# A change to a kernel

A Trainium2 kernel in raw Bass. Each change is traced through the code before it is run; then its result is given, and at the end why.

## The inputs

From the reference program:

~~~python
D_MODEL = 1024
BATCH = 1
SEQ = 256
DEPTH = 2
GMLP_GROUPS = 8
GMLP_GROUP_DIM = 64
GMLP_WIDTH = GMLP_GROUPS * GMLP_GROUP_DIM
CHUNK = 128
MLA_HEADS = 8
QK_NOPE_DIM = 64
QK_ROPE_DIM = 32
V_HEAD_DIM = 64
Q_LORA_RANK = 384
KV_LORA_RANK = 256
QK_HEAD_DIM = QK_NOPE_DIM + QK_ROPE_DIM
MLA_WIDTH = MLA_HEADS * V_HEAD_DIM
ROPE_THETA = 10000.0
Q_BLOCK = 128
IN_SPLITS = (
    GMLP_WIDTH,
    2 * GMLP_WIDTH,
    2 * GMLP_WIDTH + Q_LORA_RANK,
    2 * GMLP_WIDTH + Q_LORA_RANK + KV_LORA_RANK,
    2 * GMLP_WIDTH + Q_LORA_RANK + KV_LORA_RANK + QK_ROPE_DIM,
    2 * GMLP_WIDTH + Q_LORA_RANK + KV_LORA_RANK + QK_ROPE_DIM + D_MODEL,
)
IN_TOTAL = 2 * GMLP_WIDTH + Q_LORA_RANK + KV_LORA_RANK + QK_ROPE_DIM + 2 * D_MODEL
DENSE_FF = 2752
N_EXPERTS = 8
TOP_K = 2
EXPERT_FF = 3584
MOE_BLOCK = 128
N_DENSE = (DEPTH + 1) // 2
N_MOE = DEPTH // 2
EPS = 1e-6
kernel_name = "hybrid_gmlp_mla_moe_block"
_drawn_inputs = setup_inputs
def setup_inputs(seed: int = 0) -> dict:
    key = jax.random.key(seed)
    ks = iter(jax.random.split(key, 32))
    L, D = DEPTH, D_MODEL
    def nrm(shape, scale):
        return jax.random.normal(next(ks), shape, jnp.float32) * scale
    return {
        "x": nrm((BATCH, SEQ, D), 1.0),
        "c": nrm((BATCH, D), 1.0),
        "positions": jnp.broadcast_to(jnp.arange(SEQ, dtype=jnp.int32)[None, :], (BATCH, SEQ)),
        "ada_w": nrm((L, D, 6 * D), D ** -0.5),
        "ada_b": nrm((L, 6 * D), 0.02),
        "norm_mix_pre": 1.0 + nrm((L, D), 0.05),
        "norm_mix_post": 1.0 + nrm((L, D), 0.05),
        "norm_ffn_pre": 1.0 + nrm((L, D), 0.05),
        "norm_ffn_post": 1.0 + nrm((L, D), 0.05),
        "w_in": nrm((L, D, IN_TOTAL), D ** -0.5),
        "gmlp_ln_g": 1.0 + nrm((L, GMLP_WIDTH), 0.05),
        "gmlp_ln_b": nrm((L, GMLP_WIDTH), 0.02),
        "gmlp_ws": nrm((L, GMLP_GROUPS, CHUNK, CHUNK), CHUNK ** -0.5),
        "gmlp_bs": 1.0 + nrm((L, GMLP_GROUPS, CHUNK), 0.02),
        "mla_q_norm": 1.0 + nrm((L, Q_LORA_RANK), 0.05),
        "mla_w_uq": nrm((L, Q_LORA_RANK, MLA_HEADS * QK_HEAD_DIM), Q_LORA_RANK ** -0.5),
        "mla_kv_norm": 1.0 + nrm((L, KV_LORA_RANK), 0.05),
        "mla_w_ukv": nrm((L, KV_LORA_RANK, MLA_HEADS * (QK_NOPE_DIM + V_HEAD_DIM)), KV_LORA_RANK ** -0.5),
        "w_branch_a": nrm((L, GMLP_WIDTH, D), GMLP_WIDTH ** -0.5),
        "w_branch_b": nrm((L, MLA_WIDTH, D), MLA_WIDTH ** -0.5),
        "w_out": nrm((L, D, D), D ** -0.5),
        "ffn_w_gate": nrm((N_DENSE, D, DENSE_FF), D ** -0.5),
        "ffn_w_up": nrm((N_DENSE, D, DENSE_FF), D ** -0.5),
        "ffn_w_down": nrm((N_DENSE, DENSE_FF, D), DENSE_FF ** -0.5),
        "moe_router": nrm((N_MOE, D, N_EXPERTS), D ** -0.5),
        "moe_router_bias": nrm((N_MOE, N_EXPERTS), 0.01),
        "moe_w1": nrm((N_MOE, N_EXPERTS, D, EXPERT_FF), D ** -0.5),
        "moe_w3": nrm((N_MOE, N_EXPERTS, D, EXPERT_FF), D ** -0.5),
        "moe_w2": nrm((N_MOE, N_EXPERTS, EXPERT_FF, D), EXPERT_FF ** -0.5),
    }
def setup_inputs(seed=0):
    import zlib
    import numpy as np
    out = dict(_drawn_inputs(seed))
    spreads = {}
    factors = {'mla_q_norm': 5.888, 'gmlp_ln_b': 2.67}
    for name, (base, spread) in spreads.items():
        noise = np.random.default_rng([zlib.crc32(name.encode()), seed]).standard_normal(out[name].shape)
        drawn = base * np.exp(spread * noise) if base else spread * noise
        out[name] = __import__('jax').numpy.asarray(drawn.astype(out[name].dtype))
    for name, factor in factors.items():
        out[name] = (out[name] * factor).astype(out[name].dtype)
    return out
~~~

## The kernel

This version passes the check below. Parts that the changes do not touch are left out, as marked.

~~~python
from contextlib import ExitStack
import numpy as np
import concourse.bass as bass
from concourse import mybir
P = 128
D = 1024
SEQ = 256
T = SEQ // P
K = D // P
L = 2
GROUPS, GDIM = 8, 64
GW = GROUPS * GDIM
HEADS, NOPE, ROPE, VD = 8, 64, 32, 64
QKD = NOPE + ROPE
QR, KVR = 384, 256
QC, KC = QR // P, KVR // P
LATC = QC + KC
HALF = ROPE // 2
# ... lines 19 to 28 left out
ITEMS = EXPERTS + SPARE
CH = 2048
NRAW, NSPLIT = 7, 3
PER_ITEM = 6 * NG
# ... lines 33 to 38 stand in the diff
i32 = mybir.dt.int32
ALU = mybir.AluOpType
ACT = mybir.ActivationFunctionType
AX = mybir.AxisListType.X
SH_M, SC_M, G_M, SH_F, SC_F, G_F = range(6)
COL_C = 0
COL_ADA = COL_C + K
COL_NORM = COL_ADA + L * 6 * K
# ... lines 47 to 65 left out
def ffn_chunks():
    out = []
    for j in range(FG):
        out += [(f"fg{j}", "w_fg", (0, j), CH), (f"fu{j}", "w_fu", (0, j), CH)]
        if j:
            out.append((f"fd{j - 1}", "w_fd", (0, j - 1), CH))
    return out + [(f"fd{FG - 1}", "w_fd", (0, FG - 1), CH)]
WEIGHTS = mixer_chunks(0) + ffn_chunks() + mixer_chunks(1)
CHUNK = {name: s for s, (name, _, _, _) in enumerate(WEIGHTS)}
# ... lines 75 to 87 stand in the diff
        out.append(("w", s, 0))
    return out
STREAM = stream()
RAW_OF = {(kind, n, q): r for r, (kind, n, q) in enumerate(STREAM)}
# ... lines 92 to 106 stand in the diff
    if kind == "w2":
        c = 6 * (g + 1) + 4 + half
    else:
        c = 6 * g + (0 if kind == "w1" else 2) + half
# ... lines 111 to 123 left out
X_BANKS = [(0, 1, 2, 3)] * 4
# ... lines 125 to 131 left out
def build(nc, A, out):
    with ExitStack() as ctx:
        def sb(name, shape, dt=f32):
            return ctx.enter_context(nc.sbuf_tensor(name, shape, dt))
        def sem(name):
            return ctx.enter_context(nc.semaphore(name))
        raw = sb("raw", [P, NRAW, CH])
        hi = sb("hi", [P, NSPLIT, CH], f32r)
        lo = sb("lo", [P, NSPLIT, CH], f32r)
        x = sb("x_tok", [P, T, D])
        r2 = sb("r2", [P, T * D])
        r3 = sb("r3", [P, T * D])
        r4 = sb("r4", [P, 4 * 512])
        r5 = sb("r5", [P, T * HEADS * VD])
# ... lines 146 to 152 stand in the diff
        cact = sb("silu_c", [P, K])
        AB = sb("scale_shift", [P, 2 * L, 2, K])
        ident = sb("ident", [P, P])
        ones = sb("ones", [P, P])
        before = sb("before", [P, P])
# ... lines 158 to 161 left out
        cosT, sinT = (sb(n, [P, T, HALF]) for n in ("cos", "sin"))
# ... lines 163 to 183 left out
        ps = ctx.enter_context(nc.psum_tensor("ps", [P, 8, 512], f32))
# ... lines 185 to 188 left out
        hf = r3[:, 0:K * SEQ].rearrange("p (k s) -> p k s", k=K)
# ... lines 190 to 192 left out
        pT = r3[:, 0:4 * 512].rearrange("p (u s) -> p u s", u=4)
        lat = r4[:, 0:T * LATC * P].rearrange("p (t d) -> p t d", t=T)
        S = r4[:, :].rearrange("p (u s) -> p u s", u=4)
        v_tok = r5[:, :].rearrange("p (t d) -> p t d", t=T)
        qT = r6[0:QKD, 0:HEADS * SEQ].rearrange("p (h s) -> p h s", h=HEADS)
        kT = r6[0:QKD, HEADS * SEQ:2 * HEADS * SEQ].rearrange("p (h s) -> p h s", h=HEADS)
        ln_g, ln_b = r6[:, HEADS * SEQ:HEADS * SEQ + GW], r6[:, HEADS * SEQ + GW:HEADS * SEQ + 2 * GW]
        o_tok = r6[:, 0:T * GW].rearrange("p (t d) -> p t d", t=T)
# ... lines 201 to 207 stand in the diff
        slots_i, eidx_i = r4[:, 0:P].bitcast(i32), r4[:, P:P + EXPERTS].bitcast(i32)
        tok_i = r4[:, P + EXPERTS:P + EXPERTS + T].bitcast(i32)
        ang = r4[:, 2 * P:2 * P + T * HALF].rearrange("p (t d) -> p t d", t=T)
        hs = [(r2 if g == NG - 1 else r3)[:, at:at + GRP] for g in range(NG)
              for at in [0 if g == NG - 1 else 1024 + GRP * (g % 2)]]
        def col(at, n=1):
            return cols[:, at:at + n]
        consts_in, small_in = sem("consts_in"), sem("small_in")
        x_in = sem("x_in")
        raw_full = [sem(f"raw_full{i}") for i in range(NRAW)]
        hi_done = sem("hi_done")
        raw_done = sem("raw_done")
# ... lines 220 to 227 stand in the diff
        hf_ready, hth_ready, ht_ready = sem("hf_ready"), sem("hth_ready"), sem("ht_ready")
        lat_copied, vu_done, lat_ready, latT_full = (sem(n) for n in ("lat_copied", "vu_done", "lat_ready", "latT_full"))
        latTh_ready, latT_ready = sem("latTh_ready"), sem("latT_ready")
        attn_copied, qk_ready, k_full = sem("attn_copied"), sem("qk_ready"), sem("k_full")
        qT_full, kT_full, qT_copied, kT_copied = (sem(n) for n in ("qT_full", "kT_full", "qT_copied", "kT_copied"))
        vn_ready, z_full, uz_ready = sem("vn_ready"), sem("z_full"), sem("uz_ready")
        sc_full, s_ready, nmx_ready, p_ready = (sem(n) for n in ("sc_full", "s_ready", "nmx_ready", "p_ready"))
        pT_full, pT_copied, o_full, o_ready = (sem(n) for n in ("pT_full", "pT_copied", "o_full", "o_ready"))
        brT_full, brTh_ready, brT_ready = sem("brT_full"), sem("brTh_ready"), sem("brT_ready")
        sig_done, mg_done, mth_ready, mt_ready = (sem(n) for n in ("sig_done", "mg_done", "mth_ready", "mt_ready"))
        y_full, x_done, sum_ready = sem("y_full"), sem("x_done"), sem("sum_ready")
        silu_done, hb_done, hbh_ready, hb_ready = (sem(n) for n in ("silu_done", "hb_done", "hbh_ready", "hb_ready"))
        router_full, ex_in, ex_done, sel_ready, count_full, pos_ready, gates_ready, route_ready = (
            sem(n) for n in ("router_full", "ex_in", "ex_done", "sel_ready", "count_full", "pos_ready", "gates_ready",
                             "route_ready"))
        m_pos, m_gath, m_xf, m_xh, m_x = (sem(n) for n in ("m_pos", "m_gath", "m_xf", "m_xh", "m_x"))
        m_gt, m_gtc, m_silu, m_hb, m_t, m_hh, m_h = (sem(n) for n in ("m_gt", "m_gtc", "m_silu", "m_hb", "m_t", "m_hh", "m_h"))
        m_yc, m_sc, m_acc = sem("m_yc"), sem("m_sc"), sem("m_acc")
        xn_ready, xn_out, y_zero = sem("xn_ready"), sem("xn_out"), sem("y_zero")
        first_hot, idx_full, idx_ready = sem("first_hot"), sem("idx_full"), sem("idx_ready")
        rows_in, rows_out, y_in = sem("rows_in"), sem("rows_out"), sem("y_in")
        out_done = sem("out_done")
        v_step, v_loop, v_rows = sem("v_step"), sem("v_loop"), sem("v_rows")
        p_step = sem("p_step")
        block = ctx.enter_context(nc.Block())
# ... lines 253 to 269 stand in the diff
                    sp.wait_ge(raw_done, i * PER_ITEM + (NR + c - NRAW + 1))
                    e = expert - 1 if before_ else expert
                    src = A["moe_" + kind]
                    src = src[e, g, half] if isinstance(e, int) else \
                        src[bass.ds(e, 1), g, half, :, :].rearrange("e p n -> p (e n)")
                    slot = (NR + c) % NRAW
                    sp.dma_start(raw[:, slot, :], src).then_inc(raw_full[slot], 16)
# ... lines 277 to 280 left out
            sp.wait_ge(route_ready, 1)
# ... lines 282 to 287 left out
            for t in range(T):
                sp.wait_ge(x_done, 2 * L * T - T + 1 + t)
                sp.dma_start(out[0, t * P:(t + 1) * P, :], x[:, t, :]).then_inc(out_done, 16)
            sp.wait_ge(out_done, 16 * T)
        @block.gpsimd
        def _(pool):
            pool.dma_start(pos_i[:, :], A["positions"]).then_inc(small_in, 16)
            pool.dma_start(rb[:, :], A["router_bias"].to_broadcast([P, EXPERTS])).then_inc(small_in, 16)
            def load_ws(l):
                pool.dma_start(r7[:, :], A["ws"][l]).then_inc(ws_in, 16)
            def load_ln(l):
                pool.dma_start(ln_g, A["ln_g"][l:l + 1].to_broadcast([P, GW])).then_inc(ln_in, 16)
                pool.dma_start(ln_b, A["ln_b"][l:l + 1].to_broadcast([P, GW])).then_inc(ln_in, 16)
            def load_post(dst, name, l, s):
                pool.dma_start(dst[:, :], A[name][l:l + 1].to_broadcast([P, D])).then_inc(s, 16)
# ... lines 303 to 307 left out
            pool.memset(ident[:, :], 0.0).then_inc(p_step, 1)
            pool.memset(ones[:, :], 1.0).then_inc(p_step, 1)
# ... lines 310 to 322 left out
            pool.affine_select(out=ident[:, :], in_=ident[:, :], compare_op=ALU.not_equal, fill=1.0, base=0,
                               pattern=[[-1, P]], channel_multiplier=1).then_inc(pool_setup, 1)
            pool.affine_select(out=before[:, :], in_=before[:, :], compare_op=ALU.is_gt, fill=0.0, base=0,
                               pattern=[[1, P]], channel_multiplier=-1).then_inc(pool_setup, 1)
            pool.affine_select(out=mask[:, P:2 * P], in_=mask[:, P:2 * P], compare_op=ALU.is_ge, fill=NEG, base=0,
                               pattern=[[-1, P]], channel_multiplier=1).then_inc(pool_setup, 1)
            pool.affine_select(out=lt_mask[:, :, :], in_=lt_mask[:, :, :], compare_op=ALU.is_gt, fill=0.0, base=0,
                               pattern=[[1, EXPERTS], [-1, EXPERTS]], channel_multiplier=0).then_inc(pool_setup, 1)
            pool.tensor_copy(slots[:, :], slots_i).then_inc(pool_setup, 1)
            pool.tensor_copy(eidx[:, :], eidx_i).then_inc(pool_setup, 1)
            def link(ins):
                steps[0] += 1
                ins.then_inc(p_step, 1)
                pool.wait_ge(p_step, steps[0])
# ... lines 337 to 363 left out
            m.then_inc(ang_ready, 1)
            pool.wait_ge(raw_done, RAW_OF["ada", 1, 3])
# ... lines 366 to 380 left out
            pool.memset(r6[:, 0:T * D], 0.0).then_inc(y_zero, 1)
            pool.wait_ge(y_zero, 1)
            pool.dma_start(rows_y[0:SEQ].rearrange("(t p) d -> p t d", p=P), y_exp).then_inc(rows_out, 16)
# ... lines 384 to 386 left out
            for i in range(EXPERTS):
                if i + 1 < EXPERTS:
# ... lines 389 to 393 left out
                    pool.indirect_dma_start(out=rows_y, out_offset=bass.IndirectOffsetOnAxis(ap=sidx[:, i % 2:i % 2 + 1], axis=0),
                                            in_=r5[:, :], in_offset=None, compute_op=ALU.add).then_inc(rows_out, 16)
            pool.wait_ge(rows_out, 16 * EXPERTS)
            pool.dma_start(y_exp, rows_y[0:SEQ].rearrange("(t p) d -> p t d", p=P)).then_inc(y_in, 16)
        @block.scalar
        def _(act):
            done = [0]
            def hi_part(s):
                r = RAW_OF["w", s, 0]
                e = WEIGHTS[s][3]
                act.wait_ge(raw_full[r % NRAW], 16 * (r // NRAW + 1))
                if s >= NSPLIT:
                    act.wait_ge(used, s - NSPLIT + 1)
                act.activation(hi[:, s % NSPLIT, 0:e], raw[:, r % NRAW, 0:e], ACT.Copy).then_inc(hi_done, 1)
            def upto(name, ahead=2):
                while done[0] < min(CHUNK[name] + ahead + 1, NW):
                    hi_part(done[0])
                    done[0] += 1
            def need(name):
                act.wait_ge(used, CHUNK[name] + 1)
            def item_hi(i, lo_c, hi_c):
                for c in range(lo_c, hi_c):
                    slot, s = (NR + c) % NRAW, (NW + c) % NSPLIT
                    act.wait_ge(raw_full[slot], i * (16 * PER_ITEM // NRAW) + 16 * ((NR + c) // NRAW + 1))
                    act.wait_ge(used, i * PER_ITEM + (NW + c - NSPLIT + 1))
                    act.activation(hi[:, s, :], raw[:, slot, :], ACT.Copy).then_inc(hi_done, 1)
            roots, xs = [0], [0]
            def root(n, at=0):
                roots[0] += 1
                act.wait_ge(var_ready, roots[0])
                act.activation(rstd[:, at:at + n], ms[:, at:at + n], ACT.Sqrt).then_inc(rstd_ready, 1)
            def square(src, t, at):
                act.activation(scratch[:, t, :].rearrange("p (c s) -> p c s", c=2), src, ACT.Square, scale=D ** -0.5,
                               accum_out=ms[:, at:at + 1]).then_inc(sq_done, 1)
# ... lines 428 to 434 left out
            def y_norm(n, name):
                for t in range(T):
                    if t == 0:
                        act.wait_ge(y_full, n + 1)
                    else:
# ... lines 440 to 467 stand in the diff
                    act.activation(lat[:, t, QR:QR + KVR], ps[:, bank, 0:KVR], ACT.Copy)
                    act.activation(qk[:, t, HEADS, NOPE:QKD], ps[:, bank, KVR:KVR + ROPE], ACT.Copy).then_inc(lat_copied, 1)
                root(2 * T)
                upto(f"m{l}.v1")
# ... lines 472 to 474 left out
                for kk in range(LATC):
                    act.wait_ge(latT_full, 3 * l + kk // 2 + 1)
                    at = COL_QN + l * QC + kk if kk < QC else COL_KVN + l * KC + kk - QC
                    act.activation(bTh[:, kk, :], ps[:, [5, 6, 0][kk // 2], (kk % 2) * SEQ:(kk % 2 + 1) * SEQ],
                                   ACT.Identity, scale=col(at)).then_inc(latTh_ready, 1)
# ... lines 480 to 506 left out
                def exps(u):
                    heads, keys = (4, P) if u < 2 else (2, SEQ)
                    act.wait_ge(nmx_ready, 6 * l + UNIT_AT[u] + 1)
                    for h in range(heads):
                        m = act.activation(S[:, u % 4, h * keys:(h + 1) * keys], S[:, u % 4, h * keys:(h + 1) * keys],
                                           ACT.Exp, bias=nmx[:, u, h:h + 1], scale=QKD ** -0.5,
                                           accum_out=psum_p[:, u, h:h + 1])
# ... lines 514 to 561 left out
            def ffn():
                h_hi(1)
                for j in range(FG):
# ... lines 565 to 570 left out
                    for i in (2 * j, 2 * j + 1):
# ... lines 572 to 574 left out
                        act.activation(bTh[:, i % K, :], r4[:, (i % 4) * SEQ:(i % 4 + 1) * SEQ], ACT.Copy).then_inc(hbh_ready, 1)
# ... lines 576 to 587 left out
            def gather_hi(i, par, h):
                act.wait_ge(m_xf, i * 2 + h + 1)
                act.activation(hTh[:, 4 * h:4 * h + 4, par * P:(par + 1) * P],
                               r3[:, 512 * h:512 * h + 512].rearrange("p (k s) -> p k s", k=4), ACT.Copy).then_inc(m_xh, 1)
# ... lines 592 to 594 left out
            def copy_y(i, last):
                act.wait_ge(used, i * PER_ITEM + (NW + last + 1))
                act.activation(r5[:, :].rearrange("p (c s) -> p c s", c=2), ps[:, 4:6, :], ACT.Copy).then_inc(m_yc, 1)
            def weighted_y(i, par, last):
                act.wait_ge(used, i * PER_ITEM + (NW + last + 1))
# ... lines 600 to 602 left out
            def item(i, par, first, ahead):
# ... lines 604 to 612 left out
                for g in range(NG):
# ... lines 614 to 618 left out
                    act.wait_ge(used, i * PER_ITEM + (NW + c + 1))
                    act.activation(hs[g], ps[:, g % 2, :], ACT.Silu).then_inc(m_silu, 1)
# ... lines 621 to 624 left out
                    if g == 3 and not ahead:
                        act.wait_ge(m_gt, i - (EXPERTS - 2))
                        act.activation(r4[:, 512:512 + SEQ], ps[:, 7, 0:SEQ], ACT.Copy).then_inc(m_gtc, 1)
# ... lines 628 to 655 left out
        def _(dve):
            steps = [0]
            def link(ins):
                steps[0] += 1
# ... lines 660 to 710 stand in the diff
                dve.tensor_tensor(lo[:, s % NSPLIT, 0:e], raw[:, r % NRAW, 0:e], hi[:, s % NSPLIT, 0:e].bitcast(f32),
                                  ALU.subtract).then_inc(raw_done, 1)
            def upto(name, ahead=2):
                while done[0] < min(CHUNK[name] + ahead + 1, NW):
                    s = done[0]
                    for a, (_, _, at) in enumerate(ADA_AT, len(ADA_FIRST)):
                        if at <= s < at + 4:
                            ada_quarter(a, s - at)
                    lo_part(s)
                    for a, half, _, use in SUMS:
                        if use == s:
                            ada_use(a, half)
                    done[0] += 1
            roots = [0]
            def root(n):
# ... lines 726 to 728 left out
                dve.wait_ge(rstd_ready, roots[0])
            def mean_square(src, scratch, at, width):
                return dve.scalar_tensor_tensor(scratch, src, 1.0 / width, src, ALU.mult, ALU.mult, accum_out=ms[:, at:at + 1])
            def item_lo(i, lo_c, hi_c):
                for c in range(lo_c, hi_c):
                    slot, s = (NR + c) % NRAW, (NW + c) % NSPLIT
                    dve.wait_ge(hi_done, i * PER_ITEM + (NW + c + 1))
                    dve.tensor_tensor(lo[:, s, :], raw[:, slot, :], hi[:, s, :].bitcast(f32), ALU.subtract).then_inc(raw_done, 1)
            squares = [0]
            def inverse(at):
                squares[0] += 1
                dve.wait_ge(sq_done, squares[0])
                link(dve.tensor_scalar(ms[:, at:at + 1], ms[:, at:at + 1], EPS, None, ALU.add))
                dve.reciprocal(ms[:, at:at + 1], ms[:, at:at + 1]).then_inc(var_ready, 1)
# ... lines 743 to 764 stand in the diff
                    link(dve.tensor_tensor(y_sb[:, t, :].rearrange("p (c s) -> p c s", c=2), y[t],
                                           gate[:, :].rearrange("p (c s) -> p c s", c=2), ALU.mult))
                    if t and following:
                        dve.wait_ge(rstd_ready, roots[0])
                        inverse(T)
                        residual(n, t)
                        dve.wait_ge(rstd_ready, roots[0])
                        diagonal(0)
                        inverse(T + 1)
                        dve.wait_ge(rstd_ready, roots[0])
                        diagonal(1)
                    else:
                        dve.wait_ge(rstd_ready, roots[0])
                        residual(n, t)
            def residual(n, t):
                dve.scalar_tensor_tensor(x[:, t, :], y_sb[:, t, :], rstd[:, t:t + 1], x[:, t, :], ALU.mult, ALU.add).then_inc(x_done, 1)
                dve.wait_ge(x_done, T * n + t + 1)
# ... lines 782 to 803 stand in the diff
                    mean_square(lat[:, t, 0:QR], r6[:, t * QR:(t + 1) * QR], t, QR)
                for t in range(T):
                    m = mean_square(lat[:, t, QR:], r6[:, T * QR + t * KVR:T * QR + (t + 1) * KVR], T + t, KVR)
# ... lines 807 to 813 left out
                for kk in range(LATC):
                    dve.wait_ge(latTh_ready, LATC * l + min(kk - kk % 2 + 2, LATC))
                    at = COL_QN + l * QC + kk if kk < QC else COL_KVN + l * KC + kk - QC
                    dve.scalar_tensor_tensor(bTl[:, kk, :], ps[:, [5, 6, 0][kk // 2], (kk % 2) * SEQ:(kk % 2 + 1) * SEQ],
                                             col(at), bTh[:, kk, :].bitcast(f32), ALU.mult, ALU.subtract).then_inc(latT_ready, 1)
# ... lines 819 to 840 left out
                dve.wait_ge(rope_ready, 1)
# ... lines 842 to 868 left out
                def soft(u):
# ... lines 870 to 876 left out
                    dve.tensor_tensor(sv, ps[:, S_BANK[u], :].rearrange("p (h s) -> p h s", h=heads), mb, ALU.add).then_inc(s_ready, 1)
# ... lines 878 to 880 left out
                def scale_o(t):
                    dve.wait_ge(p_ready, 6 * l + (4, 6)[t])
                    if t == 0:
                        src, dst = psum_p[:, 0:2, 0:4], rinv[:, 0, :].rearrange("p (a b) -> p a b", a=2)
                    else:
                        src, dst = psum_p[:, 2:6, 0:2], rinv[:, 1, :].rearrange("p (a b) -> p a b", a=4)
# ... lines 887 to 984 left out
            def gates():
# ... lines 986 to 1055 left out
            def gathered_lo(i, par, h):
                dve.wait_ge(m_xh, i * 2 + h + 1)
                at = slice(par * P, (par + 1) * P)
                dve.tensor_tensor(hTl[:, 4 * h:4 * h + 4, at], r3[:, 512 * h:512 * h + 512].rearrange("p (k s) -> p k s", k=4),
                                  hTh[:, 4 * h:4 * h + 4, at].bitcast(f32), ALU.subtract).then_inc(m_x, 1)
            def hidden(i, g, first):
                a = hs[g]
                dve.wait_ge(m_silu, i * NG + g + 1)
                dve.wait_ge(used, i * PER_ITEM + (NW + spot("w3", g, 1, first) + 1))
                dve.tensor_tensor(a, a, ps[:, 2 + g % 2, :], ALU.mult).then_inc(m_hb, 1)
            def hidden_lo(i, g):
                dve.wait_ge(m_hh, i * NG + g + 1)
                dve.tensor_tensor(bTl[:, 0:4, 0:P], ps[:, 6, :].rearrange("p (c s) -> p c s", c=4),
                                  bTh[:, 0:4, 0:P].bitcast(f32), ALU.subtract).then_inc(m_h, 1)
            def add_y(i, q, bank=7):
# ... lines 1071 to 1076 left out
                dve.tensor_tensor(ya, ya, ps[:, bank, :], ALU.add).then_inc(m_acc, 1)
# ... lines 1078 to 1137 left out
                        item(i, 0, True, False)
                        drain(i)
            dve.memset(small[:, 1:2], 0.0).then_inc(sum_ready, 1)
# ... lines 1141 to 1168 stand in the diff
                return hi[:, s % NSPLIT, :], lo[:, s % NSPLIT, :]
            def finish(name, m):
# ... lines 1171 to 1177 stand in the diff
                    for k in range(K):
                        m = pe.matmul(ps[:, X_BANKS[n][k // 2], (k % 2) * SEQ + t * P:(k % 2) * SEQ + (t + 1) * P],
                                      x[:, t, k * P:(k + 1) * P], diag[:, t, :], start=True, stop=True)
                        if t == T - 1 and k % 2:
                            m.then_inc(xt_full, 1)
            def by_token(name, l, width, banks):
                for h in range(2):
                    wh, wl = chunk(f"m{l}.{name}{h}")
                    for t in range(T):
                        for kk in range(4):
                            k = 4 * h + kk
                            if name == "cq" and t == 0 and k % 2 == 0:
                                pe.wait_ge(ht_ready, 8 * l + k // 2 + 1)
                            w = slice(kk * width, (kk + 1) * width)
# ... lines 1192 to 1203 stand in the diff
                pe.wait_ge(lat_ready, l + 1)
                for kk in range(LATC):
                    for t in range(T):
                        m = pe.transpose(ps[:, [5, 6, 0][kk // 2], (kk % 2) * SEQ + t * P:(kk % 2) * SEQ + (t + 1) * P],
                                         lat[:, t, kk * P:(kk + 1) * P], ident[:, :])
# ... lines 1209 to 1294 left out
                def turn_branch(i):
                    t, src = i % T, (u_g, o_tok)[i // T]
# ... lines 1297 to 1301 left out
                def gate(name, m_):
# ... lines 1303 to 1373 left out
            def ffn():
# ... lines 1375 to 1388 left out
                for j in range(FG):
                    for half, name in enumerate((f"fg{j}", f"fu{j}")):
                        wh, wl = chunk(name)
                        for m_ in range(2):
# ... lines 1393 to 1395 left out
                            for k in range(K):
                                if i == 0 and half == 0 and k % 2 == 0:
                                    pe.wait_ge(ht_ready, 4 + k // 2 + 1)
                                w = slice(k * 2 * P + m_ * P, k * 2 * P + (m_ + 1) * P)
                                m = three(ps[:, i % 3, half * SEQ:(half + 1) * SEQ], wh[:, w], wl[:, w], hTh[:, k, :], hTl[:, k, :],
                                          k == 0, k == K - 1)
                        finish(name, m)
                    if j:
                        down(j - 1)
                down(FG - 1)
            mixer(0)
# ... lines 1407 to 1413 stand in the diff
                for t in range(T):
                    m = pe.matmul(ps[:, R_BANK[t], 0:EXPERTS], hf[:, k, t * P:(t + 1) * P],
                                  col(COL_WR + k * EXPERTS, EXPERTS), start=(k == 0), stop=(k == K - 1))
                    if k == K - 1:
# ... lines 1418 to 1444 left out
            def item(i, par, first, ahead):
                def part(c):
                    pe.wait_ge(raw_done, i * PER_ITEM + (NR + c + 1))
# ... lines 1448 to 1460 left out
                if first:
# ... lines 1462 to 1464 left out
                    if ahead:
                        pe.wait_ge(pos_ready, 1)
                        pe.wait_ge(ht_ready, 16)
# ... lines 1468 to 1508 left out
            def down(i, g, c0):
                pe.wait_ge(m_h, i * NG + g + 1)
                for half in range(2):
                    n = c0 + half
                    pe.wait_ge(raw_done, i * PER_ITEM + (NR + n + 1))
# ... lines 1514 to 1547 left out
def rows_of(w, kc, tiles=None):
    *lead, k, n = w.shape
    w = w.reshape(*lead, k // (kc * P), kc, P, n)
    return np.ascontiguousarray(np.swapaxes(w, -3, -2)).reshape(*lead, k // (kc * P), P, kc * n)
# ... lines 1552 to 1555 left out
def channels(v):
    return np.moveaxis(v.reshape(*v.shape[:-1], v.shape[-1] // P, P), -1, 0).reshape(P, -1)
def lay_out(i):
    w_in = i["w_in"]
    u, v, cq, kr, ga, gb = np.split(w_in, np.cumsum([GW, GW, QR, KVR + ROPE, D]), axis=-1)
    ukv = i["mla_w_ukv"].reshape(L, KVR, HEADS, NOPE + VD)
    ukv = np.concatenate([ukv[..., :NOPE].reshape(L, KVR, -1), ukv[..., NOPE:].reshape(L, KVR, -1)], -1)
    cut = (FT - 1) * P
# ... lines 1564 to 1570 stand in the diff
        channels(i["c"]), channels(i["ada_b"]),
        channels(np.stack([i["norm_mix_pre"], i["norm_ffn_pre"]], 1)),
        channels(i["mla_q_norm"]), channels(i["mla_kv_norm"]),
        i["gmlp_bs"].transpose(2, 0, 1).reshape(P, -1),
        i["moe_router"][0].reshape(K, P, EXPERTS).transpose(1, 0, 2).reshape(P, -1)], 1)
    return {
# ... lines 1577 to 1583 stand in the diff
        "w_fg": cols_of(wide(i["ffn_w_gate"]), 2 * P), "w_fu": cols_of(wide(i["ffn_w_up"]), 2 * P), "w_fd": rows_of(fd, 2),
        "moe_w1": up(i["moe_w1"]), "moe_w3": up(i["moe_w3"]),
        "moe_w2": rows_of(i["moe_w2"][0], 2).reshape(EXPERTS, NG, 2, P, CH),
# ... lines 1587 to 1600 left out
~~~

## The check

Each version is built for the chip and then run in the instruction-level simulator with its race detector on. The run must end, and the outputs must be finite and agree with the reference within bounds. A version can fail by a data race, a semaphore race, a deadlock, NaN or inf, wrong values, a read of memory that it has not written, or a refusal by the build. The simulator fills memory that was never written with NaN and refuses most reads of bytes that still belong to an earlier tile. The race detector takes semaphore waits and drains, with what follows from them, as order. Queue order serves between TensorE's matmuls and transposes, except in the row-tile case below; on another engine it does not order a compute instruction's write after an earlier compute instruction's read, whatever the distance. It also counts as data races, when nothing orders them, two engines on one PSUM bank and 32-partition quadrant, reads included; two matmuls from different row tiles of one tiling mode into one bank and quadrant; and two Pool instructions in which different Q7 cores both read or both write the same 16 partitions, the cores being counted from each operand's start partition. A wait on an engine's compute instruction covers its earlier compute instructions. Most reads of SBUF or PSUM bytes last written under another tensor's name are refused, padding included.

## Change 1, to the kernel above

~~~diff
--- before.py
+++ after.py
@@ -33,6 +33,7 @@
 EPS = 1e-6
 NEG = -1.0e30
 LAG_SUM, LAG_USE = 3, 6
+FIRST_W = 2
 SETUP = 10 + SPARE + HALF
 f32 = mybir.dt.float32
 f32r = mybir.dt.float32r
@@ -75,13 +76,17 @@
 NW = len(WEIGHTS)
 M0, F0, M1 = 0, len(mixer_chunks(0)), len(mixer_chunks(0)) + len(ffn_chunks())
 ADA_FIRST = [(0, SH_M), (0, SC_M)]
-ADA_AT = [(0, SH_F, M0 + 2), (0, SC_F, M0 + 13), (0, G_M, M0 + 18),
+ADA_AT = [(0, SH_F, M0 + 8), (0, SC_F, M0 + 13), (0, G_M, M0 + 18),
           (1, SH_M, F0), (1, SC_M, F0 + 6), (0, G_F, F0 + 12), (1, G_M, F0 + 21),
           (1, SH_F, M1), (1, SC_F, M1 + 13), (1, G_F, M1 + 18)]
 ADA = ADA_FIRST + [(l, v) for l, v, _ in ADA_AT]
 def stream():
-    out = [("ada", a, q) for a in range(len(ADA_FIRST)) for q in range(4)]
-    for s in range(NW):
+    out = []
+    for q in range(4):
+        if q >= 2:
+            out.append(("w", q - 2, 0))
+        out += [("ada", 0, q), ("ada", 1, q)]
+    for s in range(FIRST_W, NW):
         for a, (_, _, at) in enumerate(ADA_AT):
             if at <= s < at + 4:
                 out.append(("ada", len(ADA_FIRST) + a, s - at))
@@ -92,15 +97,11 @@
 NR = len(STREAM)
 def ada_sums():
     out = []
-    for a, (l, v, at) in enumerate(ADA_AT, len(ADA_FIRST)):
-        late = at in (M0 + 18, M1 + 18)
-        for half in range(2 if v in (G_M, G_F) else 1):
-            if late:
-                out.append((a, half, at + LAG_SUM + 2 * half, at + LAG_USE + 2 * half))
-            elif v == SC_F:
-                out.append((a, half, at + LAG_SUM - 1, at + LAG_USE - 1))
-            else:
-                out.append((a, half, at + LAG_SUM * (1 + half), at + LAG_USE + LAG_SUM * half))
+    for a, (_, v, at) in enumerate(ADA_AT, len(ADA_FIRST)):
+        if v in (G_M, G_F):
+            gap = 2 if at in (M0 + 18, M1 + 18) else LAG_SUM
+            for half in range(2):
+                out.append((a, half, at + LAG_SUM + gap * half, at + LAG_USE + gap * half))
     return out
 SUMS = ada_sums()
 def spot(kind, g, half=1, first=False):
@@ -146,7 +147,8 @@
         r6 = sb("r6", [P, 2 * HEADS * SEQ])
         r7 = sb("r7", [P, D])
         gate_m = sb("gate_m", [P, D])
-        acc = sb("ada_acc", [P, D])
+        cbc = sb("c_rows", [P, D])
+        av, gv = sb("ada_sums", [P, K]), sb("ada_gate", [P, K])
         hTh, hTl = (sb(n, [P, K, SEQ], f32r) for n in ("hT_hi", "hT_lo"))
         bTh, bTl = (sb(n, [P, K, SEQ], f32r) for n in ("bT_hi", "bT_lo"))
         cols = sb("cols", [P, COLS])
@@ -201,7 +203,8 @@
         merged = r6[:, HEADS * SEQ:2 * HEADS * SEQ].rearrange("p (k s) -> p k s", k=K)
         y_exp = r6[:, 0:T * D].rearrange("p (t d) -> p t d", t=T)
         xn = r6[:, T * D:2 * T * D].rearrange("p (t d) -> p t d", t=T)
-        x_rows = acc
+        x_rows = cbc
+        gdiag = r3[:, 0:D]
         ws = r7[:, :].rearrange("p (g t) -> p g t", g=GROUPS)
         gate_f = r7
         diag = r4[:, 4 * 512 - T * P:].rearrange("p (t s) -> p t s", t=T)
@@ -220,8 +223,8 @@
         used = sem("used")
         ws_in, ln_in, post_m_in, post_f_in = (sem(n) for n in ("ws_in", "ln_in", "post_m_in", "post_f_in"))
         pool_setup, ws_masked = sem("pool_setup"), sem("ws_masked")
-        cact_ready = sem("cact_ready")
-        ada_acc, ada_full, ada_used = sem("ada_acc"), sem("ada_full"), sem("ada_used")
+        cact_ready, cbc_in = sem("cact_ready"), sem("cbc_in")
+        gdiag_ready, ada_full, ada_used, sh_full = sem("gdiag_ready"), sem("ada_full"), sem("ada_used"), sem("sh_full")
         ang_ready, rope_ready = sem("ang_ready"), sem("rope_ready")
         var_ready, rstd_ready = sem("var_ready"), sem("rstd_ready")
         sq_done, diag_ready, xt_full = (sem(n) for n in ("sq_done", "diag_ready", "xt_full"))
@@ -253,17 +256,18 @@
         @block.sync
         def _(sp):
             sp.dma_start(cols[:, :], A["cols"]).then_inc(consts_in, 16)
+            sp.dma_start(cbc[:, :], A["c"].to_broadcast([P, D])).then_inc(cbc_in, 16)
             for r, (kind, n, q) in enumerate(STREAM):
                 if r >= NRAW:
                     sp.wait_ge(raw_done, r - NRAW + 1)
                 if kind == "ada":
                     l, v = ADA[n]
-                    src, e = A["w_ada"][l, v, q], CH
+                    src, e = (A["w_ada0"][q] if n == 0 else A["w_ada"][l, v, q]), CH
                 else:
                     _, t, (a, b), e = WEIGHTS[n]
                     src = A[t][a, b]
                 sp.dma_start(raw[:, r % NRAW, 0:e], src).then_inc(raw_full[r % NRAW], 16)
-                if r == NRAW - 2:
+                if r == 0:
                     sp.dma_start(x[:, :, :], A["x"].rearrange("b (t p) d -> p (b t) d", p=P)).then_inc(x_in, 16)
             def item_loads(i, chunks, expert):
                 for c, kind, g, half, before_ in chunks:
@@ -440,28 +444,35 @@
                         need(name)
                     square(ps[:, Y_BANK[n][t]:Y_BANK[n][t] + 2, :], t, t)
                     root(1, t)
-            def h_hi(n):
-                for b in range(4):
+            def h_hi(n, parts=range(4)):
+                for b in parts:
                     act.wait_ge(hf_ready, 4 * n + b + 1)
                     act.activation(hTh[:, 2 * b:2 * b + 2, :], hf[:, 2 * b:2 * b + 2, :], ACT.Copy).then_inc(hth_ready, 1)
             act.wait_ge(consts_in, 16)
             act.activation(cact[:, :], cols[:, COL_C:COL_C + K], ACT.Silu).then_inc(cact_ready, 1)
+            act.wait_ge(cbc_in, 16)
+            act.activation(cbc[:, :], cbc[:, :], ACT.Silu).then_inc(cact_ready, 1)
             act.wait_ge(p_step, 1)
             act.activation(warm[:, :], warm[:, :], ACT.Sqrt)
             act.wait_ge(x_in, 16)
             x_norm()
-            act.wait_ge(ang_ready, 1)
-            act.activation(cosT[:, :, :], cosT[:, :, :], ACT.Sin)
-            act.activation(sinT[:, :, :], sinT[:, :, :], ACT.Sin).then_inc(rope_ready, 1)
             def mixer(l):
                 if l == 0:
-                    upto("m0.cq0", 1)
-                h_hi(2 * l)
+                    upto("m0.cq0", 0)
+                    h_hi(0, (0, 1))
+                    upto("m0.cq1", 0)
+                    h_hi(0, (2, 3))
+                else:
+                    h_hi(2 * l)
                 upto(f"m{l}.cq1")
                 need(f"m{l}.cq1")
                 for t in range(T):
                     act.activation(lat[:, t, 0:QR], ps[:, 4 + t, 0:QR], ACT.Copy).then_inc(lat_copied, 1)
                 upto(f"m{l}.kr1")
+                if l == 0:
+                    act.wait_ge(ang_ready, 1)
+                    act.activation(cosT[:, :, :], cosT[:, :, :], ACT.Sin)
+                    act.activation(sinT[:, :, :], sinT[:, :, :], ACT.Sin).then_inc(rope_ready, 1)
                 need(f"m{l}.kr1")
                 for t in range(T):
                     bank = [6, 0][t]
@@ -660,51 +671,56 @@
                 ins.then_inc(v_step, 1)
                 dve.wait_ge(v_step, steps[0])
             done, sums, gates = [0], [0], [0]
-            def acc_of(a):
-                return r5 if a == 1 else acc
             def ada_quarter(a, q):
                 l, v = ADA[a]
-                ac = acc_of(a)
                 r = RAW_OF["ada", a, q]
                 dve.wait_ge(raw_full[r % NRAW], 16 * (r // NRAW + 1))
-                if q == 0 and a > 1:
-                    dve.wait_ge(ada_full, sum(2 if ADA[b][1] in (G_M, G_F) else 1 for b in range(a)))
                 for kk in range(2):
                     w = raw[:, r % NRAW, kk * D:(kk + 1) * D]
-                    c = cact[:, 2 * q + kk:2 * q + kk + 1]
-                    if q == 0 and kk == 0:
-                        link(dve.tensor_scalar(ac[:, :], w, c, None, ALU.mult))
-                    else:
-                        m = dve.scalar_tensor_tensor(ac[:, :], w, c, ac[:, :], ALU.mult, ALU.add)
-                        if kk == 0:
-                            link(m)
+                    k = 2 * q + kk
+                    m = dve.scalar_tensor_tensor(w, w, 1.0, cbc[:, :], ALU.mult, ALU.mult, accum_out=av[:, k:k + 1])
                 m.then_inc(raw_done, 1)
                 dve.wait_ge(raw_done, r + 1)
-                if q == 3 and v in (G_M, G_F):
-                    for k in range(K):
-                        m = dve.scalar_tensor_tensor(ac[:, k * P:(k + 1) * P], ident[:, :], col(COL_ADA + (l * 6 + v) * K + k),
-                                                     ac[:, k * P:(k + 1) * P], ALU.mult, ALU.add)
-                    m.then_inc(ada_acc, 1)
-                    gates[0] += 1
-                    dve.wait_ge(ada_acc, gates[0])
+                if a == 1:
+                    ada_scale(l, v, 2 * q, 2)
+                elif q == 3:
+                    if v in (G_M, G_F):
+                        ada_gate(l, v)
+                    elif v in (SC_M, SC_F):
+                        ada_scale(l, v, 0, K)
+                    else:
+                        link(dve.tensor_tensor(AB[:, 2 * l + (v >= SH_F), 1, :], av[:, :], ada_bias(l, v), ALU.add))
+            def ada_bias(l, v):
+                at = COL_ADA + (l * 6 + v) * K
+                return cols[:, at:at + K]
+            def ada_scale(l, v, at, size):
+                n = 2 * l + (v >= SH_F)
+                what = AB[:, n, 0, at:at + size]
+                link(dve.tensor_tensor(what, av[:, at:at + size], ada_bias(l, v)[:, at:at + size], ALU.add))
+                norm = COL_NORM + n * K + at
+                link(dve.scalar_tensor_tensor(what, what, 1.0, cols[:, norm:norm + size], ALU.add, ALU.mult))
+            def ada_gate(l, v):
+                link(dve.tensor_tensor(gv[:, :], av[:, :], ada_bias(l, v), ALU.add))
+                if gates[0]:
+                    dve.wait_ge(ada_full, 2 * gates[0])
+                gates[0] += 1
+                dve.tensor_tensor(gdiag.rearrange("p (k s) -> p k s", k=K), ident[:, :].unsqueeze(1).to_broadcast([P, K, P]),
+                                  gv[:, :].unsqueeze(2).to_broadcast([P, K, P]), ALU.mult).then_inc(gdiag_ready, 1)
+            def ada_shift(q):
+                r = RAW_OF["ada", 0, q]
+                dve.wait_ge(sh_full, q + 1)
+                dve.tensor_tensor(AB[:, 0, 1, 2 * q:2 * q + 2], ps[:, 7 - q % 2, 2 * q:2 * q + 2], ada_bias(0, SH_M)[:, 2 * q:2 * q + 2],
+                                  ALU.add).then_inc(raw_done, 1)
+                dve.wait_ge(raw_done, r + 1)
             def ada_use(a, half):
                 l, v = ADA[a]
                 sums[0] += 1
                 dve.wait_ge(ada_full, sums[0])
-                n = 2 * l + (v >= SH_F)
-                if v in (G_M, G_F):
-                    gate, arrived = (gate_m, post_m_in) if v == G_M else (gate_f, post_f_in)
-                    dve.wait_ge(arrived, 16 * (l + 1))
-                    g = gate[:, half * 512:(half + 1) * 512]
-                    dve.tensor_tensor(g, ps[:, 7, :], g, ALU.mult).then_inc(ada_used, 1)
-                    dve.wait_ge(ada_used, sums[0])
-                    return
-                bias = cols[:, COL_ADA + (l * 6 + v) * K:COL_ADA + (l * 6 + v + 1) * K]
-                what = AB[:, n, 0 if v in (SC_M, SC_F) else 1, :]
-                dve.tensor_tensor(what, ps[:, 7, 0:K], bias, ALU.add).then_inc(ada_used, 1)
+                gate, arrived = (gate_m, post_m_in) if v == G_M else (gate_f, post_f_in)
+                dve.wait_ge(arrived, 16 * (l + 1))
+                g = gate[:, half * 512:(half + 1) * 512]
+                dve.tensor_tensor(g, ps[:, 7, :], g, ALU.mult).then_inc(ada_used, 1)
                 dve.wait_ge(ada_used, sums[0])
-                if v in (SC_M, SC_F):
-                    link(dve.scalar_tensor_tensor(what, what, 1.0, cols[:, COL_NORM + n * K:COL_NORM + (n + 1) * K], ALU.add, ALU.mult))
             def lo_part(s):
                 r, e = RAW_OF["w", s, 0], WEIGHTS[s][3]
                 dve.wait_ge(hi_done, s + 1)
@@ -743,22 +759,22 @@
                 roots[0] += 1
             def diagonal(t):
                 dve.tensor_scalar(diag[:, t, :], ident[:, :], rstd[:, T + t:T + t + 1], None, ALU.mult).then_inc(diag_ready, 1)
+            def h_full(n, b):
+                dve.wait_ge(xt_full, 4 * n + b + 1)
+                for k in (2 * b, 2 * b + 1):
+                    m = dve.tensor_scalar(hf[:, k, :], ps[:, X_BANKS[n][b], (k % 2) * SEQ:(k % 2 + 1) * SEQ],
+                                          AB[:, n, 0, k:k + 1], AB[:, n, 1, k:k + 1], ALU.mult, ALU.add)
+                m.then_inc(hf_ready, 1)
+            def h_rest(n, b):
+                dve.wait_ge(hth_ready, 4 * n + b + 1)
+                dve.tensor_tensor(hTl[:, 2 * b:2 * b + 2, :], hf[:, 2 * b:2 * b + 2, :],
+                                  hTh[:, 2 * b:2 * b + 2, :].bitcast(f32), ALU.subtract).then_inc(ht_ready, 1)
             def h_part(n):
-                def full(b):
-                    dve.wait_ge(xt_full, 4 * n + b + 1)
-                    for k in (2 * b, 2 * b + 1):
-                        m = dve.tensor_scalar(hf[:, k, :], ps[:, X_BANKS[n][b], (k % 2) * SEQ:(k % 2 + 1) * SEQ],
-                                              AB[:, n, 0, k:k + 1], AB[:, n, 1, k:k + 1], ALU.mult, ALU.add)
-                    m.then_inc(hf_ready, 1)
-                def rest(b):
-                    dve.wait_ge(hth_ready, 4 * n + b + 1)
-                    dve.tensor_tensor(hTl[:, 2 * b:2 * b + 2, :], hf[:, 2 * b:2 * b + 2, :],
-                                      hTh[:, 2 * b:2 * b + 2, :].bitcast(f32), ALU.subtract).then_inc(ht_ready, 1)
-                full(0)
+                h_full(n, 0)
                 for b in range(1, 4):
-                    full(b)
-                    rest(b - 1)
-                rest(3)
+                    h_full(n, b)
+                    h_rest(n, b - 1)
+                h_rest(n, 3)
             def post(n, y, gate, following):
                 for t in range(T):
                     inverse(t)
@@ -782,22 +798,33 @@
             def in_psum(n):
                 return [ps[:, b:b + 2, :] for b in Y_BANK[n]]
             dve.wait_ge(consts_in, 16)
-            dve.wait_ge(cact_ready, 1)
-            for q in range(4):
-                ada_quarter(0, q)
-            for q in range(4):
-                ada_quarter(1, q)
-                if q == 1:
-                    ada_use(0, 0)
-                    dve.wait_ge(pool_setup, 6)
-                    for t in range(T):
-                        inverse(T + t)
-                        dve.wait_ge(rstd_ready, roots[0])
-                        diagonal(t)
+            dve.wait_ge(cact_ready, 2)
+            ada_shift(0)
+            ada_quarter(1, 0)
+            dve.wait_ge(pool_setup, 6)
+            for t in range(T):
+                inverse(T + t)
+                dve.wait_ge(rstd_ready, roots[0])
+                diagonal(t)
+            ada_shift(1)
+            ada_quarter(1, 1)
+            h_full(0, 0)
+            h_full(0, 1)
             upto("m0.cq0", 0)
-            ada_use(1, 0)
+            h_rest(0, 0)
+            h_rest(0, 1)
+            ada_shift(2)
+            ada_quarter(1, 2)
+            h_full(0, 2)
+            upto("m0.cq1", 0)
+            h_rest(0, 2)
+            ada_shift(3)
+            ada_quarter(1, 3)
+            h_full(0, 3)
+            h_rest(0, 3)
             def mixer(l):
-                h_part(2 * l)
+                if l:
+                    h_part(2 * l)
                 upto(f"m{l}.kr1")
                 dve.wait_ge(lat_copied, 4 * l + 4)
                 for t in range(T):
@@ -1141,28 +1168,28 @@
             post(3, [y_exp[:, t, :].rearrange("p (c s) -> p c s", c=2) for t in range(T)], gate_f, False)
         @block.tensor
         def _(pe):
-            summed, gates = [0], [0]
+            gates = [0]
             def three(o, wh, wl, mh, ml, first, last):
                 pe.matmul(o, wh, mh, start=first, stop=False)
                 pe.matmul(o, wh, ml, start=False, stop=False)
                 return pe.matmul(o, wl, mh, start=False, stop=last)
-            def ada_sum(a, half):
-                l, v = ADA[a]
-                if v in (G_M, G_F):
-                    if half == 0:
-                        gates[0] += 1
-                    pe.wait_ge(ada_acc, gates[0])
-                else:
-                    pe.wait_ge(raw_done, RAW_OF["ada", a, 3] + 1)
-                if summed[0]:
-                    pe.wait_ge(ada_used, summed[0])
-                if v in (G_M, G_F):
-                    m = pe.matmul(ps[:, 7, :], ones[:, :], acc[:, half * 512:(half + 1) * 512], start=True, stop=True)
-                else:
-                    for k in range(K):
-                        m = pe.matmul(ps[:, 7, k:k + 1], (r5 if a == 1 else acc)[:, k * P:(k + 1) * P], ones[:, 0:1], start=True, stop=True)
-                m.then_inc(ada_full, 1)
-                summed[0] += 1
+            def ada_sum(half):
+                if half == 0:
+                    pe.wait_ge(gdiag_ready, gates[0] // 2 + 1)
+                if gates[0]:
+                    pe.wait_ge(ada_used, gates[0])
+                pe.matmul(ps[:, 7, :], ones[:, :], gdiag[:, half * 512:(half + 1) * 512], start=True, stop=True).then_inc(ada_full, 1)
+                gates[0] += 1
+            def shift_sum(q):
+                r = RAW_OF["ada", 0, q]
+                pe.wait_ge(raw_full[r % NRAW], 16 * (r // NRAW + 1))
+                if q >= 2:
+                    pe.wait_ge(raw_done, RAW_OF["ada", 0, q - 2] + 1)
+                for kk in range(2):
+                    for i in range(K):
+                        m = pe.matmul(ps[:, 7 - q % 2, 2 * q + kk:2 * q + kk + 1], raw[:, r % NRAW, i * 2 * P + kk * P:i * 2 * P + (kk + 1) * P],
+                                      cact[:, i:i + 1], start=(i == 0), stop=(i == K - 1))
+                m.then_inc(sh_full, 1)
             def chunk(name):
                 s = CHUNK[name]
                 pe.wait_ge(raw_done, RAW_OF["w", s, 0] + 1)
@@ -1171,7 +1198,7 @@
                 m.then_inc(used, 1)
                 for a, half, after, _ in SUMS:
                     if after == CHUNK[name]:
-                        ada_sum(a, half)
+                        ada_sum(half)
             def h_turn(n):
                 for t in range(T):
                     pe.wait_ge(diag_ready, T * n + t + 1)
@@ -1192,12 +1219,16 @@
                             m = three(ps[:, banks[t], 0:width], hTh[:, k, t * P:(t + 1) * P], hTl[:, k, t * P:(t + 1) * P],
                                       wh[:, w], wl[:, w], k == 0, k == K - 1)
                     finish(f"m{l}.{name}{h}", m)
+                    if name == "cq" and l == 0 and h == 0:
+                        shift_sum(3)
             pe.wait_ge(pool_setup, 6)
-            ada_sum(0, 0)
+            pe.wait_ge(cact_ready, 1)
+            shift_sum(0)
+            shift_sum(1)
             def mixer(l):
                 h_turn(2 * l)
                 if l == 0:
-                    ada_sum(1, 0)
+                    shift_sum(2)
                 by_token("cq", l, QR, (4, 5))
                 by_token("kr", l, KVR + ROPE, (6, 0))
                 by_token("v", l, GW, (1, 2))
@@ -1407,7 +1438,7 @@
             ffn()
             mixer(1)
             h_turn(3)
-            pe.wait_ge(ada_used, summed[0])
+            pe.wait_ge(ada_used, gates[0])
             for k in range(K):
                 if k % 2 == 0:
                     pe.wait_ge(hf_ready, 12 + k // 2 + 1)
@@ -1564,7 +1595,9 @@
     wide = lambda w: np.concatenate([w[..., :cut], w[..., -P:]], -1)
     w_fd = i["ffn_w_down"]
     fd = np.concatenate([w_fd[:, :cut], w_fd[:, -P:]], 1)
-    w_ada = i["ada_w"].reshape(L, 4, 2, P, 6, D).transpose(0, 4, 1, 3, 2, 5).reshape(L, 6, 4, P, CH)
+    w_ada = i["ada_w"].reshape(L, D, 6, D).transpose(0, 2, 3, 1).reshape(L, 6, 4, 2, P, D).transpose(0, 1, 2, 4, 3, 5)
+    w_ada = np.ascontiguousarray(w_ada).reshape(L, 6, 4, P, CH)
+    w_ada0 = i["ada_w"][0, :, SH_M * D:(SH_M + 1) * D].reshape(K, P, 4, 2 * P).transpose(2, 1, 0, 3).reshape(4, P, CH)
     up = lambda w: np.ascontiguousarray(
         w[0].reshape(EXPERTS, 2, 4, P, NG, GRP).transpose(0, 4, 1, 3, 2, 5)).reshape(EXPERTS, NG, 2, P, CH)
     pack = np.concatenate([
@@ -1577,7 +1610,7 @@
         "x": i["x"], "cols": pack, "positions": i["positions"][0].reshape(T, P).T, "router_bias": i["moe_router_bias"],
         "ln_g": i["gmlp_ln_g"], "ln_b": i["gmlp_ln_b"], "post_m": i["norm_mix_post"], "post_f": i["norm_ffn_post"],
         "ws": i["gmlp_ws"].transpose(0, 3, 1, 2).reshape(L, P, GROUPS * P),
-        "w_ada": w_ada, "w_cq": rows_of(cq, 4), "w_kr": rows_of(kr, 4), "w_v": rows_of(v, 4), "w_u": rows_of(u, 4),
+        "w_ada": w_ada, "w_ada0": w_ada0, "c": i["c"].reshape(1, D), "w_cq": rows_of(cq, 4), "w_kr": rows_of(kr, 4), "w_v": rows_of(v, 4), "w_u": rows_of(u, 4),
         "w_uq": cols_of(i["mla_w_uq"], QR), "w_ukv": rows_of(ukv, KC),
         "w_ga": cols_of(ga, 2 * P), "w_gb": cols_of(gb, 2 * P),
         "w_ab": cols_of(np.concatenate([i["w_branch_a"], i["w_branch_b"]], 1), 2 * P), "w_o": rows_of(i["w_out"], 2),
~~~

### Trace

1. Hunks in diff order.
 - `FIRST_W = 2`, `ADA_AT`, `stream()`: the load order, with shift quarters interleaved with scale quarters and chunks w0 and w1.
 - `ada_sums`: only the gates G_M and G_F remain.
 - `acc` becomes `cbc`, with new `av` and `gv`. `x_rows` aliases `cbc`; `gdiag` is `r3[:, 0:D]`.
 - Semaphores: `cbc_in`, `gdiag_ready`, `sh_full` added; `ada_acc` removed.
 - sync: `cbc` load, `w_ada0` source, `x` load after r == 0.
 - scalar: `h_hi` gets parts, Silu of `cbc`, and the `ang_ready` wait with both Sin moves from before `mixer` to after `upto("m0.kr1")`.
 - vector: quarters as row sums, `ada_scale`, `ada_gate`, `ada_shift`, split `h_full`/`h_rest`, a hand-ordered start.
 - tensor: `ada_sum(half)`, `shift_sum(q)` into banks 7 and 6.
 - host: `w_ada` transposed, `w_ada0` and `c` added.

2. Does DVE's order of `raw_done` match the stream? Stream: r0 = shift0, r1 = scale0, r2 = shift1, r3 = scale1, r4 = w0, r5 = shift2, r6 = scale2, r7 = w1, r8 = shift3, r9 = scale3, r10 = w2. DVE runs `ada_shift(0)`, `ada_quarter(1, 0)`, `ada_shift(1)`, `ada_quarter(1, 1)`, `upto("m0.cq0", 0)` (lo_part(0) only), `ada_shift(2)`, `ada_quarter(1, 2)`, lo_part(1), `ada_shift(3)`, `ada_quarter(1, 3)`. That yields 1 to 10 in stream order. The earliest `ADA_AT` is 8, so no quarter enters those `upto` calls. Counts agree.

3. Can the start deadlock? Loads r0 to r6 go at once; r7 waits for `raw_done` 1, r8 for 2, r9 for 3. PE runs shift 0, shift 1, `h_turn(0)`, shift 2, cq0, shift 3, cq1. `h_turn` needs the diagonals, which DVE forms before `ada_shift(1)`. cq0 needs `raw_done` 5 and `ht_ready` 1 and 2, from `h_rest(0, 0)` and `h_rest(0, 1)`. Those need `hth_ready` from scalar's `h_hi(0, (0, 1))`, behind hi_part(0) (raw r4). `ada_shift(3)` needs `sh_full` 4, after cq0, whose inputs DVE has already given. cq1 at k = 4 and 6 needs `ht_ready` 3 and 4, from `h_rest(0, 2)` before `ada_shift(3)` and `h_rest(0, 3)` after it. The chain advances.

4. Banks 7 and 6. shift 2 reuses bank 7 after `raw_done` >= RAW_OF("ada",0,0)+1 = 1, incremented by the DVE read itself; shift 3 reuses bank 6 after 3. kr0 writes bank 6 only once PE has passed `raw_done` 11 and `ht_ready` 4, both later on DVE than `ada_shift(3)`. Each column's eight-matmul group completes before the next `start`, so the clearing of a bank's written bits that the Trainium skill describes for PSUM harms no open group.

5. Values. `w_ada0` is [q, p, k, 256], and PE takes `i * 2 * P + kk * P`, contracting with `cact[:, i:i + 1]`: output partition is the channel, column 2q+kk. `w_ada` is [l, v, q, p, kk, Din] against broadcast silu(c): row sum into `av[:, 2q+kk]`. `h_full(0, b)` reads k = 2b, 2b+1, produced by shift b and scale quarter b. These agree.

6. `av`, `gv`, `cbc`. Each quarter ends with `dve.wait_ge(raw_done, r + 1)`; every consumer of `av` is linked. `cbc` is loaded under `cbc_in` and rewritten by scalar, and DVE waits `cact_ready` 2. The second gate writes `gv` only after `ada_use` waited for `ada_full`, which follows `gdiag_ready`, hence the earlier read of `gv`. Closed.

7. `gdiag` lies on bytes shared with `hf` and `pT`. PE's last read of the previous `gdiag` is closed by `dve.wait_ge(ada_full, 2 * gates[0])`. Its relation to `pT` and the FFN use of `r3` depends on omitted lines; no claim is made.

8. The moved `ang_ready` wait. Which accesses did it order? `ang = r4[:, 2 * P:2 * P + T * HALF]`, columns 256 to 287 of `r4`. `lat = r4[:, 0:T * LATC * P]`, so `lat[:, 0, 0:QR]` is columns 0 to 383 of `r4`. These overlap in columns 256 to 287.
 Before the change, scalar executed `act.wait_ge(ang_ready, 1)` ahead of `mixer`, therefore ahead of the copy into `lat`. Afterwards scalar runs `need("m0.cq1")`, then `act.activation(lat[:, t, 0:QR], ...)` for t = 0 and 1, then `upto("m0.kr1")`, and only then waits for `ang_ready`.

9. Is there another path from Pool's angle work to the `lat` copy? `need("m0.cq1")` is `used` >= 2, from PE. PE has waited on `pool_setup` 6, `cact_ready`, `raw_full`, `raw_done`, `diag_ready`, `ht_ready`. DVE has waited on `pool_setup` 6, `sq_done`, `rstd_ready`, `hi_done` and the like. The only printed Pool signal among these is `pool_setup`, whose six increments sit on the affine_selects and the copies of `slots` and `eidx`. The increment `m.then_inc(ang_ready, 1)` comes later in Pool's program, after `def link` and an omitted block. `pool_setup` does cover `slots_i` and `eidx_i`, but not work after it. `rope_ready` follows `ang_ready` and DVE waits on it only later.

10. Could the angle work precede `pool_setup`? The instructions touching `ang` are in omitted lines. The name, its view in `r4`, and `ang_ready` on an instruction after `pool_setup` place the last use of `ang` in the block that ends with that increment; this is a strong reading rather than a quoted line. Pool being early in time does not help: the Trainium skill has engines as independent instruction streams joined only by semaphores, so scalar's write to `r4` columns 256 to 287 and Pool's accesses there lack an order.

11. The Sin move itself: `cosT` and `sinT` are still written in place after `ang_ready`, and DVE waits `rope_ready` after `lat_copied` 4, while scalar issues Sin before the kr copies. No cycle arises. Pool's next wait, `raw_done` >= RAW_OF("ada", 1, 3) = 9, is reached without `rope_ready`.

12. Weighing. The start order, banks and values hold. The fault met first is scalar's copy of the q latents into `r4` while Pool may still use `ang` in the same bytes, since the wait that separated them now stands behind the copy. The `gdiag` overlay is a second, unprovable risk. The forecast is a data race between Pool and scalar on `r4`.

Verdict before the run: it fails with a data race (chance of passing: 13 in 100).

### Result

The version failed with a data race.

~~~text
RaceCondition: Single-core race (core 0)
WRITE(r4) without proper synchronization with prior op READ(r4) which is Pool instruction #43, but this WRITE is only synchronized with Pool instructions through #42.
Prior Instruction I-962 :  PL TensorCopy out=[dt.float32@slot_vals_set:[[8, 128], [4, 2]]] in=[dt.int32@r4_set+136:[[2048, 128], [1, 2]]] 
Current Instruction I-1138 : ACT Activation wait:S[used]>=2 out=[dt.float32@r4_set:[[2048, 128], [1, 384]]] in=[dt.float32@ps_set+2048:[[4096, 128], [1, 384]], 0, 1, 0] func=ActivationFunctionType.Copy  update:S[lat_copied]++1
~~~

## Trying a fix

Step 8 names the moved `ang_ready` wait. The message's overlap is `tok_i`: `r4_set+136` is P + EXPERTS, inside scalar's `[1, 384]` write from `r4` column 0. Steps 9 and 10 explain why `pool_setup` stops at #42 and misses #43. The wait must precede the first `lat` copy.

~~~diff
--- before.py
+++ after.py
@@ -467,9 +467,10 @@
                 upto(f"m{l}.cq1")
                 need(f"m{l}.cq1")
+                if l == 0:
+                    act.wait_ge(ang_ready, 1)
                 for t in range(T):
                     act.activation(lat[:, t, 0:QR], ps[:, 4 + t, 0:QR], ACT.Copy).then_inc(lat_copied, 1)
                 upto(f"m{l}.kr1")
                 if l == 0:
-                    act.wait_ge(ang_ready, 1)
                     act.activation(cosT[:, :, :], cosT[:, :, :], ACT.Sin)
                     act.activation(sinT[:, :, :], sinT[:, :, :], ACT.Sin).then_inc(rope_ready, 1)
~~~

Pool reaches `ang_ready` after instruction #43, so the wait orders both `tok_i` and `ang` before scalar's copies. The Sin calls stay later and remain covered. Pool's printed wait on `raw_done` comes after that increment, and the kernel before the change waited even earlier, so a cycle is unlikely. The remaining risk is a second fault that the first hid, chiefly `gdiag` on `r3` or the reuse of `cbc` as `x_rows`, whose neighbouring lines are partly left out. Chance of passing: 80 in 100.

The patched version passed the check.

The run confirms that waiting for `ang_ready` before the `lat` copies closes the race; the patched version was not run on a chip. It is a cure: the Sin calls keep their later place. Given up is the overlap of layer 0's q-latent copies and `upto("m0.kr1")` with unfinished angle work. The line that reads `tok_i` is left out of the printed code. That `ang_ready` comes after instruction #43 was therefore inferred in the try. The message, which disappears with the earlier wait, bears it out.

## Why change 1 failed

The deciding rule comes from the check's statement: semaphore waits order accesses, and a wait on an engine's compute instruction covers its earlier compute instructions. Before the change the wait stood ahead of `mixer`, so it protected scalar's copies from all of Pool's earlier reads of `r4`, whatever tensor they were meant for.

On a chip the hazard is real. The Trainium skill's architecture page has engines as independent streams joined only by semaphores, so a late Pool could read latents as token numbers. Whether timing ever allows that is not run.

The trace in hindsight. Step 8 decided it, by the moved wait, but the pair it named was `ang`, columns 256 to 287; the reported read is of `tok_i`. Step 9 listed `slots_i` and `eidx_i` and passed over the third integer view there.

Steps 9 and 10 rested on left-out Pool lines. The message settles that some Pool read of `r4` lies beyond what is synchronized, but it does not show the `ang` accesses themselves.

The `gdiag` doubt of step 7 remains in the patched version, which leaves those lines as they are. The check accepted them, and nothing more is shown.

To carry over. When a semaphore wait is moved later on an engine, list every read and write that stood behind it and now stands ahead of it, and what other engines do on the strength of those. Compare each with what the signalling engine read or wrote before its increment, and with the DMAs and other engines' accesses it had waited for by then, through every view of the same bytes and not only the one the wait is named for. Where the bytes overlap and at least one of the two accesses is a write, or two engines share a PSUM bank and quadrant, other waits or drains, with what follows from them, must still order the two.
